# A change to a kernel

A Trainium2 kernel in raw Bass. Each change is traced through the code before it is run; then its result is given, and at the end why.

## The inputs

From the reference program:

~~~python
D_MODEL = 2048
BATCH = 1
SEQ = 256
DEPTH = 1
DEC_BATCH = 8
DEC_SEQ = 8
PAST_LEN = 2048
PAGE_SIZE = 128
N_HEADS = 16
N_KV = 4
HPG = N_HEADS // N_KV
HEAD_DIM = 64
ROPE_DIM = HEAD_DIM // 4
ROPE_THETA = 500000.0
BLOCK = 64
N_SEL = 16
WINDOW = 512
Q_BLOCK = 16
RW_HEADS = 16
RW_HEAD = 64
RW_DIM = RW_HEADS * RW_HEAD
LORA_W = 64
LORA_A = 64
LN_X_EPS = 64e-5
D_FF = 5632
CONV_W = 3
NORM_EPS = 1e-6
ATT_DIM = N_HEADS * HEAD_DIM
KV_COLS = 2 * N_KV * HEAD_DIM
SHIFT_COLS = 3 * RW_DIM + LORA_W + LORA_A
PROJ_SIZES = (ATT_DIM, KV_COLS, KV_COLS, KV_COLS, 3 * N_HEADS, SHIFT_COLS, 2 * D_MODEL)
RWKV_SIZES = (RW_DIM, RW_DIM, RW_DIM, LORA_W, LORA_A)
PROJ_COLS = ATT_DIM + 3 * KV_COLS + 3 * N_HEADS + SHIFT_COLS + 2 * D_MODEL
NEG = -1e30
kernel_name = 'nsa_rwkv7_convffn_hybrid_step'
~~~

The reference program's inputs, by name, type and shape:

~~~text
x_prompt: float32 [1, 256, 2048]
x_sample: float32 [8, 8, 2048]
cache_kv_cmp: float32 [1, 160, 128, 2, 4, 64]
cache_kv_sel: float32 [1, 160, 128, 2, 4, 64]
page_table: int32 [8, 16]
cache_kv_win: float32 [1, 8, 512, 2, 4, 64]
state_wkv: float32 [1, 8, 16, 64, 64]
state_shift: float32 [1, 8, 3200]
state_conv: float32 [1, 8, 2, 11264]
norm1_g: float32 [1, 2048]
w_in: float32 [1, 2048, 9904]
q_gain: float32 [1, 64]
k_gains: float32 [1, 3, 64]
w_cmp: float32 [1, 2, 64, 64]
mu_shift: float32 [1, 3200]
w0: float32 [1, 1024]
w_lora_w: float32 [1, 64, 1024]
a0: float32 [1, 1024]
w_lora_a: float32 [1, 64, 1024]
k_k: float32 [1, 1024]
k_a: float32 [1, 1024]
r_k: float32 [1, 1024]
ln_x_w: float32 [1, 1024]
ln_x_b: float32 [1, 1024]
w_branch_a: float32 [1, 1024, 2048]
w_branch_b: float32 [1, 1024, 2048]
w_out: float32 [1, 2048, 2048]
norm2_g: float32 [1, 2048]
w_up: float32 [1, 2048, 11264]
conv_w: float32 [1, 3, 11264]
conv_b: float32 [1, 11264]
w_down: float32 [1, 5632, 2048]
~~~

## The kernel

This version passes the check below. Parts that the changes do not touch are left out, as marked.

~~~python
from contextlib import ExitStack
import numpy as np
import concourse.bass as bass
from concourse import mybir
F32 = mybir.dt.float32
F32R = mybir.dt.float32r
I32 = mybir.dt.int32
ALU = mybir.AluOpType
ACT = mybir.ActivationFunctionType
AX = mybir.AxisListType
ds = bass.ds
DM = 2048
T = 256
DB = 8
TS = 8
# ... lines 16 to 19 left out
HPG = NH // NKV
# ... lines 21 to 23 left out
BLOCK = 64
NSEL = 16
WIN = 512
# ... lines 27 to 29 left out
DFF = 5632
EPS = 1e-6
NEG = -1e30
P = 128
NS = DB * TS
NT = T + NS
# ... lines 36 to 39 left out
C_SHIFT = C_GATE + 3 * NH
C_MERGE = C_SHIFT + SHIFT
KD = DM // P
NPG = PAST // PAGE
NBLK = PAST // BLOCK
TOK = [(0, 128), (128, 128), (256, 64)]
NP_BLK = T // BLOCK
CH = 16
WORK = 18680
RING = KD * NT + 3 * 4096
# ... lines 50 to 89 left out
    for size, top in ((CH, 128), (TS, 64)):
# ... lines 91 to 113 left out
        self.sem, self.names, self.cursor = sem, list(names), 0
    def done(self, name, ins):
        assert self.names[self.cursor] == name, (self.names[self.cursor], name)
        self.cursor += 1
        ins.then_inc(self.sem, 1)
    def turn(self):
        assert self.cursor == len(self.names), self.names[self.cursor:]
        self.cursor = 0
    def start(self, eng):
        eng.sem_inc(self.sem, 1)
    def at(self, name, turn=0):
# ... lines 125 to 129 left out
        self.eng, self.sem, self.n, self.base, self.before = eng, sem, 0, 0, None
# ... lines 131 to 140 left out
        self.base, self.n, self.before = 0, self.before + self.per * turns, None
class Parts:
    SLOTS, KG, COLS = 4, 4, 256
    def __init__(self, nc, scope, sems, name, granules):
        def sb(part, dt):
            return scope.enter_context(nc.sbuf_tensor(f"{name}_{part}", [P, self.SLOTS, self.KG, self.COLS], dt))
        self.nc = nc
        self.raw, self.hi, self.lo = sb("raw", F32), sb("hi", F32R), sb("lo", F32R)
        self.landed, self.rounded, self.split, self.used = sems["landed"], sems["rounded"], sems["split"], sems["used"]
        self.first = sems["count"]
        sems["count"] += granules
    def start_split(self, dve):
        if self.first == 0:
            dve.sem_inc(self.split, self.SLOTS)
    def start_use(self, pe):
        if self.first == 0:
            pe.sem_inc(self.used, self.SLOTS)
    def load(self, sp, at, j, src, n=256, before_dma=None):
        sp.wait_ge(self.split, at + (self.first + j + 1))
        if before_dma is not None:
            before_dma(sp)
        sp.dma_start(self.raw[:, j % 4, :, 0:n], src).then_inc(self.landed[j % 4], 16)
    def round(self, act, at, j, n=256):
        act.wait_ge(self.landed[j % 4], at * 4 + 16 * ((self.first + j) // 4 + 1))
        act.wait_ge(self.used, at + (self.first + j + 1))
        self.nc.scalar.copy(self.hi[:, j % 4, :, 0:n], self.raw[:, j % 4, :, 0:n]).then_inc(self.rounded, 1)
    def cut(self, dve, at, j, n=256):
        dve.wait_ge(self.rounded, at + (self.first + j + 1))
        self.nc.vector.tensor_tensor(self.lo[:, j % 4, :, 0:n], self.raw[:, j % 4, :, 0:n],
                                     self.hi[:, j % 4, :, 0:n].bitcast(F32), ALU.subtract).then_inc(self.split, 1)
    def ready(self, pe, at, j):
        pe.wait_ge(self.split, at + (self.first + j + 1 + self.SLOTS))
    def done(self, eng, at, j):
        eng.wait_ge(self.used, at + (self.first + j + 1 + self.SLOTS))
def build_layer(nc, a, o):
    top = ExitStack()
    with top:
        _layer(nc, a, o, top)
def _layer(nc, a, o, top):
    def sb(name, shape, dt=F32):
        return top.enter_context(nc.sbuf_tensor(name, shape, dt))
    def sem(name):
        return top.enter_context(nc.semaphore(name))
    def settled(eng):
        eng.sem_inc(passed, 1)
    const_in = sem("const_in")
    passed = sem("passed")
    cst = sb("cst", [P, NCONST])
    vecs = sb("vecs", [P, NVEC])
    conv = sb("conv", [P, 4, 88])
    gains = sb("gains", [P, 4, HD])
# ... lines 192 to 198 stand in the diff
    def ring_of(scope, name):
        return scope.enter_context(nc.sbuf_tensor(name, [P, RING], F32))[:, :]
    bank = [top.enter_context(nc.psum_tensor(f"bank{i}", [P, 512], F32)) for i in range(8)]
    def const(name, *shape):
        at, n = CONST[name]
        v = cst[:, at:at + n]
        if len(shape) == 2:
            v = v.rearrange("p (a b) -> p a b", b=shape[1])
        if len(shape) == 3:
            v = v.rearrange("p (a b c) -> p a b c", b=shape[1], c=shape[2])
        return v
    def vec(name, t):
        return vecs[:, VEC[name][0] + t:VEC[name][0] + t + 1]
    class Carve:
# ... lines 213 to 226 left out
    ident = const("ident")
    win_stores = sem("win_stores")
    def three_passes(out, wh, wl, xh, xl, weights_first, first, last):
        for n, (wp, xp) in enumerate(((wh, xh), (wh, xl), (wl, xh)) if weights_first else ((wh, xh), (wl, xh), (wh, xl))):
            lhs, rhs = (wp, xp) if weights_first else (xp, wp)
            ins = nc.tensor.matmul(out, lhs, rhs, start=first and n == 0, stop=last and n == 2)
        return ins
    def tile_pair(pe, parts, at, j, banks, nL, cols=(0, 1)):
# ... lines 235 to 240 left out
        last.then_inc(parts.used, 1)
    def norm_full(dve, k, full, gain, rstd, normed, lowered):
        if k >= 2:
            dve.wait_ge(lowered, k - 1)
        nc.vector.scalar_tensor_tensor(out=full[:, k % 2, :], in0=xT[:, k, :], scalar=vec(gain, k), in1=rstd,
                                       op0=ALU.mult, op1=ALU.mult).then_inc(normed, 1)
    def norm_low(dve, k, full, nL, halved, lowered):
        dve.wait_ge(halved, k + 1)
        nc.vector.tensor_tensor(nL[:, k, :], full[:, k % 2, :], nH[:, k, :].bitcast(F32), ALU.subtract).then_inc(lowered, 1)
    def norm_parts(dve, full, nL, gain, rstd, normed, halved, lowered):
        for k in range(KD):
            norm_full(dve, k, full, gain, rstd, normed, lowered)
            if k:
                norm_low(dve, k - 1, full, nL, halved, lowered)
        norm_low(dve, KD - 1, full, nL, halved, lowered)
    def norm_high(act, full, normed, halved):
        for k in range(KD):
            act.wait_ge(normed, k + 1)
            nc.scalar.copy(nH[:, k, :], full[:, k % 2, :]).then_inc(halved, 1)
    parts_sems = dict(landed=[sem(f"parts_landed{s}") for s in range(Parts.SLOTS)], rounded=sem("parts_rounded"),
                      split=sem("parts_split"), used=sem("parts_used"), count=0)
    products = ExitStack()
    nL = low_part(products, "n_lo_qkv")
    def load_and_norm():
# ... lines 265 to 268 left out
        sq = w(2, NT)
        rms = w(NT)
        rstd = w(NT)
        grow = w(4 * HD)
        full = w(2, NT)
        vec_in, x_in = sem("vec_in"), sem("x_in")
        vec_t, vec_got, x_t, x_got = sem("vec_t"), sem("vec_got"), sem("x_t"), sem("x_got")
        squared, summed, rooted, inverted, normed, halved, lowered = (
# ... lines 277 to 279 left out
            def _(sp):
                sp.dma_start(cst[:, :], a["shape_constants"]).then_inc(const_in, 16)
                for t, (t0, n) in enumerate(TOK):
                    src = a["x_prompt"][0, t0:t0 + n, :] if t < 2 else a["x_sample"].rearrange("b t d -> (b t) d")
                    sp.dma_start(xin[0:n, t, :], src).then_inc(x_in, 16)
# ... lines 285 to 342 left out
    def project_qkv():
# ... lines 344 to 347 left out
        parts = Parts(nc, products, parts_sems, "qkv", 44)
        made, taken, cleared, low_out = sem("qkv_made"), sem("qkv_taken"), sem("qkv_cleared"), sem("qkv_low_out")
        norm_sq, rooted, ready, stored = sem("qkv_sq"), sem("qkv_root"), sem("qkv_ready"), sem("qkv_stored")
        wv = a["w_in"].rearrange("l (k p) c -> p (l k) c", p=P)
# ... lines 352 to 355 left out
        with nc.Block() as block:
            @block.sync
            def _(sp):
                def store_rows(j):
# ... lines 360 to 362 left out
                    for t, (t0, n) in enumerate(TOK):
                        src = pkv[0:n, t, ATT + j * KVC:ATT + (j + 1) * KVC]
                        if t < 2:
                            dst = o["kv_%s_prompt" % name][0, 0, t0:t0 + n].rearrange("t c g d -> t (c g d)")
                            sp.dma_start(dst, src).then_inc(stored, 16)
                        elif name != "win":
                            dst = o["kv_%s_sample" % name].rearrange("l b t c g d -> (l b t) (c g d)")
                            sp.dma_start(dst, src).then_inc(stored, 16)
                        else:
                            for b in range(DB):
                                dst = o["kv_win_sample"][0, b, WIN - TS:WIN].rearrange("t c g d -> t (c g d)")
# ... lines 374 to 422 left out
            def _(pool):
                nc.gpsimd.memset(pkv[64:P, 2, :], 0.0).then_inc(cleared, 1)
                pool.dma_start(low_dram, nL[:, :, :]).then_inc(low_out, 16)
                pool.wait_ge(low_out, 16)
# ... lines 427 to 470 left out
    def prompt_setup():
# ... lines 472 to 477 left out
        zeroed, q_t, q_got, multiplied, sum_made, sum_got, kct, kcgot = (
            sem(f"ps_{n}") for n in ("zeroed", "q_t", "q_got", "mult", "sum_made", "sum_got", "kct", "kcgot"))
        with nc.Block() as block:
# ... lines 481 to 537 left out
            def _(pool):
                for t, (t0, n) in enumerate(TOK):
                    for gp in range(2):
                        src = pkv[0:n, t, gp * 512:gp * 512 + 512].rearrange("p (e h d) -> p h e d", e=2, d=HD)
                        dst = qp[0:n, t, gp * 512:gp * 512 + 512].rearrange("p (h e d) -> p h e d", e=2, d=HD)
                        nc.gpsimd.tensor_copy(dst, src).then_inc(permuted, 1)
                nc.gpsimd.memset(qrows[:, :, :, :], 0.0).then_inc(zeroed, 1)
            @block.vector
            def _(dve):
                dve.wait_ge(kc_in, 32)
                for t in range(2):
                    shape = [P, 2, NKV, HD]
                    nc.vector.tensor_tensor(prod[:, t, :].rearrange("p (c g d) -> p c g d", c=2, d=HD),
                                            pkv[:, t, ATT:ATT + KVC].rearrange("p (c g d) -> p c g d", c=2, d=HD),
                                            wcmp.unsqueeze(2).to_broadcast(shape), ALU.mult).then_inc(multiplied, 1)
# ... lines 553 to 556 left out
    def prompt_attention():
# ... lines 558 to 564 left out
        S = v(2, 2, T)
# ... lines 566 to 580 left out
        turned, copied = sem("pa_turned"), sem("pa_copied")
# ... lines 582 to 584 left out
        with nc.Block() as block:
# ... lines 586 to 672 left out
            def _(dve):
# ... lines 674 to 677 left out
                with dve.Fori(0, HPG) as h:
# ... lines 679 to 687 left out
                    for e in range(2):
                        ps = bank[2 + e][:, 0:32].rearrange("p (a e b c) -> p a e b c", a=2, e=2, b=2)[:, :, e]
                        dst = sc.rearrange("p (a e b) c -> p a e b c", e=2, b=2)[:, :, e]
# ... lines 691 to 707 left out
                    def out(u):
# ... lines 709 to 717 left out
                        dst = orow[:, qi, :].rearrange("p (g h d) -> p g h d", h=HPG, d=HD)[:, 2 * gp + e, ds(h, 1), :].rearrange("p a d -> p (a d)")
# ... lines 719 to 728 left out
    def sample_attention():
# ... lines 730 to 738 left out
        S = v2(PAST + TS)
# ... lines 740 to 746 left out
        slot = dict(s0=pages[0], s1=pages[1], s2=pages[2], s3=pages[3], w=pages[4], c0=pages[5], c1=more[0], c2=more[1], c3=more[2])
        landed = {n: sem(f"sa_landed_{n}") for n in slot}
# ... lines 749 to 759 left out
        with nc.Block() as block:
            @block.sync
            def _(sp):
                cmp_, sel_ = (a[n][0].rearrange("n t c g d -> n t (c g d)") for n in ("cache_kv_cmp", "cache_kv_sel"))
                def load(name, cache, b):
                    for j in range(4):
                        page = sp.value_load(table[0:1, ds(b * NPG + (4 * int(name[1]) + j), 1)].bitcast(I32), min_val=0, max_val=cache.shape[0] - 1)
                        sp.dma_start(slot[name][:, j:j + 1, :], cache[ds(page, 1), :, :].rearrange("n t c -> t n c")).then_inc(landed[name], 16)
# ... lines 768 to 1020 left out
    nL = low_part(products, "n_lo_shift")
# ... lines 1022 to 1033 left out
        ub = v(4, 1 + T + DB * (TS + 1))
        parts = Parts(nc, products, parts_sems, "shift", 52)
        taken, low_in = sem("sh_taken"), sem("sh_low_in")
        prev_in, prev_t, prev_got = sem("sh_prev_in"), sem("sh_prev_t"), sem("sh_prev_got")
        mixed, kept, zeroed = sem("sh_mixed"), sem("sh_kept"), sem("sh_zeroed")
        last_t, last_got, last_out = sem("sh_last_t"), sem("sh_last_got"), sem("sh_last_out")
        wv = a["w_in"].rearrange("l (k p) c -> p (l k) c", p=P)[:, :, C_SHIFT:C_MERGE]
# ... lines 1041 to 1090 left out
                def take_chunk(i, c):
                    parts.done(act, i * 16, 4 * c + 3)
                    for g in (2 * c, 2 * c + 1):
                        act.wait_ge(mixed, i * 8 + (g + 1))
                        act.wait_ge(kept, i * 8 + (g + 1))
                        take(g % 4, g % 4, prevT[:, ds(i * 8 + g, 1), :].rearrange("p a b -> p b a"))
                def turn(i, first):
                    for c in range(4):
                        for g in range(4 * c, 4 * c + 4):
                            parts.round(act, i * 16, g)
                        if c:
                            take_chunk(i, c - 1)
                        elif not first:
                            take_chunk(i - 1, 3)
# ... lines 1105 to 1152 left out
                def turn(i, first):
                    for c in range(4):
                        for g in range(4 * c, 4 * c + 4):
                            parts.cut(dve, i * 16, g)
                        if c:
                            mix_chunk(i, c - 1)
                        elif not first:
                            mix_chunk(i - 1, 3)
# ... lines 1161 to 1176 left out
        lora_in, tanhed, made, taken = sem("lr_in"), sem("lr_tanh"), sem("lr_made"), sem("lr_taken")
        with nc.Block() as block:
            @block.sync
            def _(sp):
                sp.dma_start(lora[0:64, :], a["w_lora_w"][0]).then_inc(lora_in, 16)
                sp.dma_start(lora[64:128, :], a["w_lora_a"][0]).then_inc(lora_in, 16)
# ... lines 1183 to 1194 left out
            def _(act):
                nc.scalar.activation(th[0:64, :], z[0:64, 24, :], ACT.Tanh).then_inc(tanhed, 1)
                for g in range(16):
                    t, e = g // 2, g % 2
                    act.wait_ge(made, g + 1)
                    nc.scalar.activation((rate if e else decay_in)[:, t, :], bank[g % 4][:, 0:NT], ACT.Sigmoid,
                                         bias=vec("a0" if e else "w0", t)).then_inc(taken, 1)
    low_rank()
    def recurrence():
        PAD = 3 * P
        v = Carve(ringflat)
        lw, lg, kk0, kk, k2, bb, bon, tmp = (v(NT) for _ in range(8))
        before, to_end = v(NT), v(NT)
# ... lines 1208 to 1219 left out
        S = v2(17, HD)
# ... lines 1221 to 1252 left out
        zeroed = sem("rw_zeroed")
# ... lines 1254 to 1260 left out
        with nc.Block() as block:
            @block.sync
            def _(sp):
                sp.sem_inc(state_out, 1)
                def load(p):
                    sp.wait_ge(PE2.sem, PE2.before(p))
                    for e in range(2):
                        src = a["state_wkv"][0, :, ds(p * 2 + e, 1), :, :].rearrange("b h v k -> v (b h) k")
                        sp.dma_start(srows[0:64, :, e * HD:(e + 1) * HD], src).then_inc(state_in, 16)
                def store(p):
                    sp.wait_ge(AC.sem, AC.at("out_p", p))
                    for e in range(2):
                        dst = o["wkv_prompt"][0, 0, ds(p * 2 + e, 1), :, :].rearrange("h v k -> v h k")
                        sp.dma_start(dst, orows[0:64, 0:1, e * HD:(e + 1) * HD]).then_inc(state_out, 16)
                        dst = o["wkv_sample"][0, :, ds(p * 2 + e, 1), :, :].rearrange("b h v k -> v (b h) k")
# ... lines 1276 to 1283 left out
            def _(pe):
# ... lines 1285 to 1294 left out
                def rows(p, n):
                    q, j = n // 3, n % 3
                    if n == 0:
                        pe.wait_ge(DV2.sem, DV2.at("ready", p))
# ... lines 1299 to 1464 left out
            def _(act):
# ... lines 1466 to 1479 left out
                def rows(p):
# ... lines 1481 to 1732 left out
    nL = low_part(products, "n_lo_merge")
    w = Carve(work, 8 * NT)
    mT = w(KD, NT)
    def merge():
# ... lines 1737 to 1739 left out
        parts = Parts(nc, products, parts_sems, "merge", 64)
        landed = [sem(f"mg_landed{i}") for i in range(2)]
        low_in, multiplied, gated, merged = sem("mg_low_in"), sem("mg_multiplied"), sem("mg_gated"), sem("mg_merged")
        wi = a["w_in"].rearrange("l (k p) c -> p (l k) c", p=P)[:, :, C_MERGE:]
        branch = [a[n].rearrange("l (k p) c -> p (l k) c", p=P) for n in ("w_branch_a", "w_branch_b")]
        with nc.Block() as block:
# ... lines 1746 to 1756 left out
            def _(pool):
                pool.dma_start(nL[:, :, :], low_dram).then_inc(low_in, 16)
            @block.tensor
            def _(pe):
# ... lines 1761 to 1763 left out
                with pe.Fori(0, 8) as i:
                    for s, src in enumerate((oT, yT)):
# ... lines 1766 to 1768 left out
                        pe.wait_ge(landed[s], i * 16 + 16)
                        for h in range(2):
# ... lines 1771 to 1773 left out
                            last.then_inc(multiplied, 1)
            @block.scalar
            def _(act):
# ... lines 1777 to 1781 left out
                def turn(i, first):
# ... lines 1783 to 1786 left out
                    for g in range(4, 8):
                        parts.round(act, i * 8, g)
                    gate(i, 0)
                act.sem_inc(gated, 4)
                turn(0, True)
                with act.Fori(1, 8) as i:
# ... lines 1793 to 1795 left out
            def _(dve):
                dve.sem_inc(merged, 2)
                parts.start_split(dve)
                own = Chain(dve, sem("mg_dve"))
                def merge_turn(i):
                    own.body(i, 4)
                    for h in range(2):
                        for s in range(2):
                            dve.wait_ge(gated, i * 4 + (2 * s + h + 1 + 4))
                            dve.wait_ge(multiplied, i * 4 + (2 * s + h + 1 + 4))
                            own(nc.vector.tensor_tensor(pr[:, 2 * s + h, :], sg[:, 2 * s + h, :], bank[4 + 2 * s + h][:, 0:NT], ALU.mult))
                        nc.vector.tensor_tensor(mT[:, ds(i * 2 + h, 1), :].rearrange("p a t -> p (a t)"), pr[:, h, :], pr[:, 2 + h, :], ALU.add).then_inc(merged, 1)
                    dve.wait_ge(merged, i * 2 + 4)
                def turn(i, first):
                    for g in range(4):
                        parts.cut(dve, i * 8, g)
                    if not first:
                        merge_turn(i - 1)
                    for g in range(4, 8):
                        parts.cut(dve, i * 8, g)
                turn(0, True)
                with dve.Fori(1, 8) as i:
                    turn(i, False)
# ... lines 1819 to 1839 stand in the diff
                        k = c % 2 * 8
                        sp.dma_start(slots[:, c], wv[:, k:k + 8, ds(i * 512 + c // 2 * 256, 256)]).then_inc(landed[c], 16)
# ... lines 1842 to 1847 stand in the diff
                        for h in range(2):
                            g = c // 2 * 2 + h
                            if c % 2 == 0:
                                pe.wait_ge(added, i * 4 + (g + 1))
                            for k in range(8):
                                last = nc.tensor.matmul(bank[g][:, 0:NT], slots[:, c, k, h * P:(h + 1) * P], mT[:, c % 2 * 8 + k, :],
                                                        start=c % 2 == 0 and k == 0, stop=c % 2 == 1 and k == 7)
                        last.then_inc(used, 1)
                pe.wait_ge(added, KD + 4)
                for k in range(KD):
                    pe.wait_ge(squared, k + 1)
                    nc.tensor.matmul(bank[0][:, 0:NT], const("ones"), sq[:, k % 2, :], start=k == 0, stop=k == KD - 1).then_inc(summed, 1)
            @block.vector
            def _(dve):
                dve.sem_inc(added, 4)
                with dve.Fori(0, 4) as i:
                    for g in range(4):
                        dve.wait_ge(used, i * 4 + (2 * (g // 2) + 2 + 4))
                        x = xT[:, ds(i * 4 + g, 1), :].rearrange("p a t -> p (a t)")
                        nc.vector.tensor_tensor(x, x, bank[g][:, 0:NT], ALU.add).then_inc(added, 1)
                dve.wait_ge(added, KD + 4)
                for k in range(KD):
                    if k >= 2:
# ... lines 1871 to 1904 stand in the diff
            return x[:, lo:lo + T], s[:, :, lo:lo + TS]
# ... lines 1906 to 1926 stand in the diff
                    for s in range(2):
                        for q in range(4):
                            last = nc.tensor.transpose(bank[6 + s][0:2 + 2 * DB, q * P:(q + 1) * P], tails[:, 4 * s + q, :], ident)
                    last.then_inc(turned, 1)
                def turn(i, first):
# ... lines 1932 to 1956 stand in the diff
                    for s in range(2):
                        nc.scalar.copy(trow[0:2 + 2 * DB, s, :], bank[6 + s][0:2 + 2 * DB, :]).then_inc(copied, 1)
                    act.wait_ge(copied, i * 2 + (2 + 1))
                    for s in range(2):
                        cols = ds(i * 512 + s * DFF, 512)
                        act.dma_start(o["conv_prompt"][0, 0, :, cols], trow[0:2, s, :]).then_inc(stored, 16)
                        act.dma_start(o["conv_sample"].rearrange("l b w c -> (l b w) c")[:, cols], trow[2:2 + 2 * DB, s, :]).then_inc(stored, 16)
                def turn(i, first):
                    for c in range(4):
# ... lines 1966 to 1977 stand in the diff
                        act.wait_ge(mixed, i * 8 + (g + 1))
                        act.wait_ge(kept, i * 8 + (g + 1))
                        s = ub[:, u, 2 + T:].rearrange("p (b t) -> p b t", t=TS + 2)
                        pr = prev[:, ds(i * 4 + (f + v * NF), 1), :].rearrange("p a (b j) -> p (a b) j", j=2)
                        nc.scalar.copy(s[:, :, 0:2], pr)
                        nc.scalar.copy(s[:, :, 2:], bank[u][:, T:NT].rearrange("p (b t) -> p b t", t=TS))
                        nc.scalar.copy(ub[:, u, 2:2 + T], bank[u][:, 0:T]).then_inc(taken, 1)
                    if c % 2 == 1:
# ... lines 1986 to 2002 stand in the diff
                        pool.wait_ge(turned, i + 1)
                        settled(pool)
                        u = g % 4
                        s = ub[:, u, 2 + T:].rearrange("p (b t) -> p b t", t=TS + 2)
                        dst = tails[:, 4 * v + f, :]
                        nc.gpsimd.tensor_copy(dst[:, 0:2], ub[:, u, T:T + 2])
# ... lines 2009 to 2028 stand in the diff
                        own(nc.vector.tensor_scalar(cp, p0, tap(0), tap(3), ALU.mult, ALU.add))
                        stt(out=cs, in0=s1, scalar=tap(1), in1=cs, op0=ALU.mult, op1=ALU.add)
                        own(stt(out=cp, in0=p1, scalar=tap(1), in1=cp, op0=ALU.mult, op1=ALU.add))
                        stt(out=cs, in0=s2, scalar=tap(2), in1=cs, op0=ALU.mult, op1=ALU.add)
                        stt(out=cp, in0=p2, scalar=tap(2), in1=cp, op0=ALU.mult, op1=ALU.add).then_inc(mixed, 1)
                    if c % 2 == 1:
                        dve.wait_ge(mixed, i * 8 + (2 * c + 2 + 4))
# ... lines 2036 to 2135 stand in the diff
          "w_up", "conv_w", "conv_b", "w_down"]
OUTPUTS = [("y_prompt", (1, T, DM)), ("y_sample", (DB, TS, DM)),
           ("kv_cmp_prompt", (1, 1, T, 2, NKV, HD)), ("kv_cmp_sample", (1, DB, TS, 2, NKV, HD)),
           ("kv_sel_prompt", (1, 1, T, 2, NKV, HD)), ("kv_sel_sample", (1, DB, TS, 2, NKV, HD)),
           ("kv_win_prompt", (1, 1, T, 2, NKV, HD)), ("kv_win_sample", (1, DB, WIN, 2, NKV, HD)),
           ("wkv_prompt", (1, 1, NH, HD, HD)), ("wkv_sample", (1, DB, NH, HD, HD)),
           ("shift_prompt", (1, 1, SHIFT)), ("shift_sample", (1, DB, SHIFT)),
           ("conv_prompt", (1, 1, 2, 2 * DFF)), ("conv_sample", (1, DB, 2, 2 * DFF))]
def kernel(**inputs):
    import concourse.bacc as bacc
    from concourse.bass_utils import run_bass_kernel_spmd
# ... lines 2147 to 2154 left out
~~~

## The check

Each version is built for the chip and then run in the instruction-level simulator with its race detector on. The run must end, and the outputs must be finite and agree with the reference within bounds. A version can fail by a data race, a semaphore race, a deadlock, NaN or inf, wrong values, a read of memory that it has not written, or a refusal by the build. The simulator fills memory that was never written with NaN and refuses most reads of bytes that still belong to an earlier tile.

## Change 1, to the kernel above

~~~diff
--- before.py
+++ after.py
@@ -192,7 +192,8 @@
     xT = sb("xT", [P, KD, NT])
     oT = sb("oT", [P, 8, NT])
     nH = sb("n_hi", [P, KD, NT], F32R)
-    work = sb("work", [P, WORK])
+    mixer = ExitStack()
+    work = mixer.enter_context(nc.sbuf_tensor("work", [P, WORK], F32))
     low_dram = nc.dram_tensor("n_lo_kept", (P, KD, NT), F32R, kind="Internal").ap()
     def low_part(scope, name):
         return scope.enter_context(nc.sbuf_tensor(name, [P, KD, NT], F32R))
@@ -1819,21 +1820,28 @@
                 merge_turn(7)
     merge()
     products.close()
-    ffn = ExitStack()
-    nL = low_part(ffn, "n_lo_ffn")
     output = ExitStack()
+    oflat = oT[:, :, :].rearrange("p a b -> p (a b)")
+    NF = DFF // P
+    prev = oflat[:, 0:2 * NF * 2 * DB].rearrange("p (a b) -> p a b", b=2 * DB)
+    rstd2 = oflat[:, 2 * NF * 2 * DB:2 * NF * 2 * DB + NT]
     def project_out():
         landed = [sem(f"wo_landed{i}") for i in range(4)]
         used, added = sem("wo_used"), sem("wo_added")
         squared, summed, rooted, inverted = sem("wo_squared"), sem("wo_summed"), sem("wo_rooted"), sem("wo_inverted")
-        normed, halved, lowered = sem("n2_normed"), sem("n2_halved"), sem("n2_lowered")
+        rows_in, rows_t, rows_got = sem("up_rows_in"), sem("up_rows_t"), sem("up_rows_got")
+        later = output.enter_context(nc.sbuf_tensor("rows_later", [P, 24 * P], F32))
+        rows = [work[0:2 * DB, 7680:11776], work[0:2 * DB, 11776:15872], later[0:2 * DB, :]]
+        GROUPS = (32, 32, 24)
         v = Carve(work, 0)
-        sq, rms, rstd, full = v(2, NT), v(NT), v(NT), v(2, NT)
+        sq, rms = v(2, NT), v(NT)
         wv = a["w_out"].rearrange("l (k p) c -> p (l k) c", p=P)
         slots = output.enter_context(nc.sbuf_tensor("ring_out", [P, 4, 8, 256], F32))
         with nc.Block() as block:
             @block.sync
             def _(sp):
+                for g, n in enumerate(GROUPS):
+                    sp.dma_start(rows[g], a["state_conv"].rearrange("l b w c -> (l b w) c")[:, 4096 * g:4096 * g + n * P]).then_inc(rows_in, 16)
                 with sp.Fori(0, 4) as i:
                     for c in range(4):
                         sp.wait_ge(used, i * 4 + (c + 1))
@@ -1842,6 +1850,11 @@
             @block.tensor
             def _(pe):
                 pe.sem_inc(used, 4)
+                pe.wait_ge(rows_in, 48)
+                for g, n in enumerate(GROUPS):
+                    for t in range(n):
+                        last = nc.tensor.transpose(bank[4 + g][:, 16 * t:16 * t + 16], rows[g][:, t * P:(t + 1) * P], ident[0:2 * DB, 0:2 * DB])
+                last.then_inc(rows_t, 1)
                 with pe.Fori(0, 4) as i:
                     for c in range(4):
                         pe.wait_ge(landed[c], i * 16 + 16)
@@ -1871,34 +1884,39 @@
                         dve.wait_ge(summed, k - 1)
                     nc.vector.tensor_tensor(sq[:, k % 2, :], xT[:, k, :], xT[:, k, :], ALU.mult).then_inc(squared, 1)
                 dve.wait_ge(rooted, 1)
-                nc.vector.reciprocal(rstd, rms).then_inc(inverted, 1)
-                dve.wait_ge(inverted, 1)
-                norm_parts(dve, full, nL, "norm2_g", rstd, normed, halved, lowered)
+                nc.vector.reciprocal(rstd2, rms).then_inc(inverted, 1)
             @block.scalar
             def _(act):
+                act.wait_ge(rows_t, 1)
+                for g, n in enumerate(GROUPS):
+                    nc.scalar.copy(prev[:, 32 * g:32 * g + n, :], bank[4 + g][:, 0:16 * n].rearrange("p (a b) -> p a b", b=16)).then_inc(rows_got, 1)
                 act.wait_ge(summed, KD)
                 nc.scalar.activation(rms, bank[0][:, 0:NT], ACT.Sqrt, bias=const("eps")[:, 0:1], scale=1.0 / DM).then_inc(rooted, 1)
-                norm_high(act, full, normed, halved)
     project_out()
     output.close()
-    w = Carve(work)
-    NF = DFF // P
-    gT = w(NF, NT)
-    def up_and_conv():
-        rows = work[0:2 * DB, 0:2 * DFF]
-        prev = w(2 * NF, 2 * DB)
-        UB = 2 + T + DB * (TS + 2)
-        ub = w(4, UB)
-        cb = w(4, NT)
-        ov = Carve(oT[:, :, :].rearrange("p a b -> p (a b)"))
-        tails = ov(8, 2 + 2 * DB)
-        trow = ov(2, 512)
-        parts = Parts(nc, ffn, parts_sems, "up", 16 * (NF // 4))
-        rows_in, rows_t, rows_got, zeroed = sem("up_rows_in"), sem("up_rows_t"), sem("up_rows_got"), sem("up_zeroed")
-        taken, tapped, mixed, active, done = sem("up_taken"), sem("up_tapped"), sem("up_mixed"), sem("up_active"), sem("up_done")
-        kept, turned, copied, stored = sem("up_kept"), sem("up_turned"), sem("up_copied"), sem("up_stored")
+    mixer.close()
+    nL = sb("n_lo_ffn", [P, KD, NT], F32R)
+    parts = Parts(nc, top, parts_sems, "ffn", 0)
+    PART = (24, 20)
+    gH = sb("g_hi", [P, PART[0], NT], F32R)
+    gL = sb("g_lo", [P, PART[0], NT], F32R)
+    ffn_work = sb("ffn_work", [P, 2800])
+    w = Carve(ffn_work)
+    UB = 2 + T + DB * (TS + 2)
+    ub = w(4, UB)
+    cb = w(4, NT)
+    tails = w(8, 2 + 2 * DB)
+    trow = oflat[:, 1408:1408 + 1024].rearrange("p (a b) -> p a b", b=512)
+    zeroed, normed, halved, lowered = sem("up_zeroed"), sem("n2_normed"), sem("n2_halved"), sem("n2_lowered")
+    taken, mixed, active = sem("up_taken"), sem("up_mixed"), sem("up_active")
+    multiplied, high, low = sem("up_multiplied"), sem("up_high"), sem("up_low")
+    kept, turned, copied, stored = sem("up_kept"), sem("up_turned"), sem("up_copied"), sem("up_stored")
+    up_own = sem("up_dve_own")
+    def up_and_conv(i0, i1):
+        begin = i0 == 0
         wv = a["w_up"].rearrange("l (k p) c -> p (l k) c", p=P)
-        NTURN = NF // 4
+        parts.first = parts_sems["count"] - 16 * i0
+        parts_sems["count"] += 16 * (i1 - i0)
         def seg(x, lo, n, width):
             base = 2 if width > TS else 0
             s = x[:, base + T:].rearrange("p (b t) -> p b t", t=width)
@@ -1906,21 +1924,14 @@
         with nc.Block() as block:
             @block.sync
             def _(sp):
-                sp.dma_start(rows, a["state_conv"].rearrange("l b w c -> (l b w) c")).then_inc(rows_in, 16)
-                with sp.Fori(0, NTURN) as i:
+                with sp.Fori(i0, i1) as i:
                     for g in range(16):
                         c, k = g // 4, g % 4 * 4
                         parts.load(sp, i * 16, g, wv[:, k:k + 4, ds(i * 512 + ((c // 2) * 256 + (c % 2) * DFF), 256)])
             @block.tensor
             def _(pe):
-                parts.start_use(pe)
-                pe.sem_inc(turned, 1)
-                pe.wait_ge(rows_in, 16)
-                for g in range(3):
-                    for t in range(32 * g, min(32 * g + 32, 2 * NF)):
-                        last = nc.tensor.transpose(bank[g][:, 16 * (t - 32 * g):16 * (t - 32 * g) + 16], rows[:, t * P:(t + 1) * P], ident[0:2 * DB, 0:2 * DB])
-                last.then_inc(rows_t, 1)
-                pe.wait_ge(rows_got, 3)
+                if begin:
+                    pe.sem_inc(turned, 1)
                 def tails_to_rows(i):
                     pe.wait_ge(kept, i * 8 + (8 + 4))
                     pe.wait_ge(copied, i * 2 + 1)
@@ -1932,25 +1943,27 @@
                     for c in range(4):
                         pe.wait_ge(taken, i * 8 + (2 * c + 2))
                         for g in range(4 * c, 4 * c + 4):
+                            if begin and first and c == 0:
+                                pe.wait_ge(lowered, 4 * g + 4)
                             tile_pair(pe, parts, i * 16, g, bank[2 * (c % 2):2 * (c % 2) + 2], nL)
                         if c == 1 and not first:
                             tails_to_rows(i - 1)
-                turn(0, True)
-                with pe.Fori(1, NTURN) as i:
+                turn(i0, True)
+                with pe.Fori(i0 + 1, i1) as i:
                     turn(i, False)
-                tails_to_rows(NTURN - 1)
+                tails_to_rows(i1 - 1)
             @block.scalar
             def _(act):
-                act.sem_inc(stored, 1)
-                act.sem_inc(taken, 4)
-                act.sem_inc(copied, 1)
-                own = Chain(act, sem("up_act_own"))
-                act.wait_ge(rows_t, 1)
-                for g in range(3):
-                    n = min(32, 2 * NF - 32 * g)
-                    nc.scalar.copy(prev[:, 32 * g:32 * g + n, :], bank[g][:, 0:16 * n].rearrange("p (a b) -> p a b", b=16)).then_inc(rows_got, 1)
-                act.wait_ge(rows_got, 3)
-                act.wait_ge(zeroed, 1)
+                if begin:
+                    act.sem_inc(stored, 1)
+                    act.sem_inc(taken, 4)
+                    act.sem_inc(copied, 1)
+                    norm_high(act, cb, normed, halved)
+                    act.wait_ge(zeroed, 1)
+                def high_part(i, f):
+                    for h in range(2):
+                        act.wait_ge(multiplied, i * 4 + (f + h + 1))
+                        nc.scalar.copy(gH[:, ds(i * 4 + (f + h - 4 * i0), 1), :], cb[:, h:h + 1, :]).then_inc(high, 1)
                 def rows_out(i):
                     act.wait_ge(turned, i + 2)
                     act.wait_ge(stored, i * 64 + 1)
@@ -1966,12 +1979,16 @@
                         for g in range(4 * c, 4 * c + 4):
                             parts.round(act, i * 16, g)
                         if c:
-                            take_chunk(i, c - 1)
+                            take_chunk(i, c - 1, first)
                         elif not first:
-                            take_chunk(i - 1, 3)
+                            take_chunk(i - 1, 3, first)
                         if c == 2 and not first:
                             rows_out(i - 1)
-                def take_chunk(i, c):
+                def take_chunk(i, c, first):
+                    if c == 2:
+                        high_part(i, 0)
+                    elif c == 0 and not first:
+                        high_part(i - 1, 2)
                     parts.done(act, i * 16, 4 * c + 3)
                     for g in (2 * c, 2 * c + 1):
                         f, v, u = c // 2 * 2 + g % 2, c % 2, g % 4
@@ -1986,17 +2003,19 @@
                         act.wait_ge(mixed, i * 8 + (2 * c + 4))
                         for h in range(2):
                             nc.scalar.activation(cb[:, h, :], cb[:, h, :], ACT.Silu).then_inc(active, 1)
-                turn(0, True)
-                with act.Fori(1, NTURN) as i:
+                turn(i0, True)
+                with act.Fori(i0 + 1, i1) as i:
                     turn(i, False)
-                take_chunk(NTURN - 1, 3)
-                rows_out(NTURN - 1)
-                act.wait_ge(stored, 64 * NTURN + 1)
+                take_chunk(i1 - 1, 3, False)
+                rows_out(i1 - 1)
+                high_part(i1 - 1, 2)
+                act.wait_ge(stored, 64 * i1 + 1)
             @block.gpsimd
             def _(pool):
-                pool.sem_inc(kept, 4)
-                nc.gpsimd.memset(ub[:, :, 0:2], 0.0).then_inc(zeroed, 1)
-                with pool.Fori(0, NTURN) as i:
+                if begin:
+                    pool.sem_inc(kept, 4)
+                    nc.gpsimd.memset(ub[:, :, 0:2], 0.0).then_inc(zeroed, 1)
+                with pool.Fori(i0, i1) as i:
                     for g in range(8):
                         f, v = g // 4 * 2 + g % 2, g // 2 % 2
                         pool.wait_ge(taken, i * 8 + (g + 1 + 4))
@@ -2009,20 +2028,31 @@
                         nc.gpsimd.tensor_copy(dst[:, 2:].rearrange("p (b j) -> p b j", j=2), s[:, :, TS:TS + 2]).then_inc(kept, 1)
             @block.vector
             def _(dve):
-                dve.sem_inc(mixed, 4)
-                dve.sem_inc(done, 2)
-                own = Chain(dve, sem("up_dve_own"))
+                own = Chain(dve, up_own)
                 stt = nc.vector.scalar_tensor_tensor
-                dve.wait_ge(zeroed, 1)
-                parts.start_split(dve)
-                def convolve(i, c):
+                if begin:
+                    dve.sem_inc(mixed, 4)
+                    dve.sem_inc(low, 2)
+                    norm_parts(dve, cb, nL, "norm2_g", rstd2, normed, halved, lowered)
+                    dve.wait_ge(lowered, KD)
+                    dve.wait_ge(zeroed, 1)
+                def low_part_of(i, f):
+                    for h in range(2):
+                        dve.wait_ge(high, i * 4 + (f + h + 1))
+                        t = ds(i * 4 + (f + h - 4 * i0), 1)
+                        nc.vector.tensor_tensor(gL[:, t, :], cb[:, h:h + 1, :], gH[:, t, :].bitcast(F32), ALU.subtract).then_inc(low, 1)
+                def convolve(i, c, first):
+                    if c == 2:
+                        low_part_of(i, 0)
+                    elif c == 0 and not first:
+                        low_part_of(i - 1, 2)
                     own.body(i * 4 + c, 4)
                     for g in (2 * c, 2 * c + 1):
                         f, v, u = c // 2 * 2 + g % 2, c % 2, g % 4
                         dve.wait_ge(taken, i * 8 + (g + 1 + 4))
                         def tap(j):
                             return conv[:, j, ds(i * 4 + (f + v * NF), 1)]
-                        dve.wait_ge(done, i * 4 + (f + 1))
+                        dve.wait_ge(low, i * 4 + (c // 2 * 2 + 2))
                         cp, cs = cb[:, u, 0:T], cb[:, u, T:NT].rearrange("p (b t) -> p b t", t=TS)
                         (p0, s0), (p1, s1), (p2, s2) = (seg(ub[:, u], j, T, TS + 2) for j in range(3))
                         nc.vector.tensor_scalar(cs, s0, tap(0), tap(3), ALU.mult, ALU.add)
@@ -2036,100 +2066,133 @@
                         for h in range(2):
                             f = c // 2 * 2 + h
                             dve.wait_ge(active, i * 4 + (f + 1))
-                            nc.vector.tensor_tensor(gT[:, ds(i * 4 + f, 1), :].rearrange("p a t -> p (a t)"), cb[:, h, :], cb[:, 2 + h, :], ALU.mult).then_inc(done, 1)
+                            nc.vector.tensor_tensor(cb[:, h, :], cb[:, h, :], cb[:, 2 + h, :], ALU.mult).then_inc(multiplied, 1)
                 def turn(i, first):
                     for c in range(4):
                         for g in range(4 * c, 4 * c + 4):
                             parts.cut(dve, i * 16, g)
                         if c:
-                            convolve(i, c - 1)
+                            convolve(i, c - 1, first)
                         elif not first:
-                            convolve(i - 1, 3)
-                turn(0, True)
-                with dve.Fori(1, NTURN) as i:
+                            convolve(i - 1, 3, first)
+                turn(i0, True)
+                with dve.Fori(i0 + 1, i1) as i:
                     turn(i, False)
-                convolve(NTURN - 1, 3)
-    up_and_conv()
-    ffn.close()
-    def down():
-        landed = [sem(f"dn_landed{i}") for i in range(4)]
-        used, made, added, turned, copied, stored = (sem(f"dn_{n}") for n in ("used", "made", "added", "turned", "copied", "stored"))
-        v = Carve(work, NF * NT)
-        yrow = v(2, 3, 256)
+                convolve(i1 - 1, 3, False)
+                low_part_of(i1 - 1, 2)
+    def down(part, per_turn, turns):
+        final = part == 1
+        KG = PART[part] // 4
+        K0 = PART[0] * part
+        added = sem(f"dn_added{part}")
+        if final:
+            rows_t, rows_got, y_out = sem("dn_rows_t"), sem("dn_rows_got"), sem("dn_y_out")
+        yo = oT[:, 0:4, :]
+        yrow = Carve(ffn_work)(2, 3, 256)
         wv = a["w_down"].rearrange("l (k p) c -> p (l k) c", p=P)
-        KQ = NF // 4
-        slots = top.enter_context(nc.sbuf_tensor("ring_down", [P, 4, KQ, 256], F32))
-        slot = [slots[:, c] for c in range(4)]
+        parts.first = parts_sems["count"]
+        parts_sems["count"] += KG * 8
+        N = KG * per_turn
         with nc.Block() as block:
             @block.sync
             def _(sp):
-                with sp.Fori(0, 4) as i:
-                    for u in range(2):
-                        for c in range(4):
-                            sp.wait_ge(used, i * 8 + (4 * u + c + 1))
-                            sp.dma_start(slot[c], wv[:, KQ * c:KQ * (c + 1), ds(i * 512 + u * 256, 256)]).then_inc(landed[c], 16)
+                with sp.Fori(0, turns) as i:
+                    for g in range(N):
+                        k = K0 + g % KG * 4
+                        parts.load(sp, i * N, g, wv[:, k:k + 4, ds(i * (per_turn * 256) + g // KG * 256, 256)])
+            @block.tensor
+            def _(pe):
+                if final:
+                    pe.sem_inc(rows_t, 4)
+                def to_rows(i, c):
+                    for h in range(2):
+                        pe.wait_ge(added, i * (2 * per_turn) + (2 * c + h + 1 + 4))
+                        pe.wait_ge(rows_got, i * (4 * per_turn) + (4 * c + 2 * h + 2))
+                        for t, (t0, n) in enumerate(TOK):
+                            last = nc.tensor.transpose(bank[4 + 2 * (c % 2) + h][0:n, t * P:(t + 1) * P], yo[:, 2 * (c % 2) + h, t0:t0 + n], ident)
+                        last.then_inc(rows_t, 1)
+                def turn(i, first):
+                    for c in range(per_turn):
+                        pe.wait_ge(added, i * (2 * per_turn) + (2 * c + 2))
+                        for q in range(KG):
+                            g = c * KG + q
+                            parts.ready(pe, i * N, g)
+                            for h in range(2):
+                                for kk in range(4):
+                                    k = 4 * q + kk
+                                    cols = slice(h * P, (h + 1) * P)
+                                    last = three_passes(bank[2 * (c % 2) + h][:, 0:NT], parts.hi[:, g % 4, kk, cols], parts.lo[:, g % 4, kk, cols],
+                                                        gH[:, k, :], gL[:, k, :], True, k == 0, k == 4 * KG - 1)
+                            last.then_inc(parts.used, 1)
+                        if final:
+                            if c:
+                                to_rows(i, c - 1)
+                            elif not first:
+                                to_rows(i - 1, per_turn - 1)
+                turn(0, True)
+                with pe.Fori(1, turns) as i:
+                    turn(i, False)
+                if final:
+                    to_rows(turns - 1, per_turn - 1)
             @block.scalar
             def _(act):
-                act.sem_inc(copied, 8)
-                act.sem_inc(stored, 48)
-                with act.Fori(0, 4) as i:
-                    for u in range(2):
-                        act.wait_ge(stored, i * 96 + (48 if u else 48))
-                        for h in range(2):
-                            act.wait_ge(turned, i * 4 + (2 * u + h + 1 + 4))
-                            b = bank[4 + 2 * u + h]
-                            nc.scalar.copy(yrow[:, u, 0:2, h * P:(h + 1) * P], b[:, 0:256].rearrange("p (a b) -> p a b", b=P)).then_inc(copied, 1)
-                            nc.scalar.copy(yrow[0:64, u, 2, h * P:(h + 1) * P], b[0:64, 256:384]).then_inc(copied, 1)
-                        act.wait_ge(copied, i * 8 + (4 * u + 4 + 8))
-                        cols = ds(i * 512 + u * 256, 256)
-                        for t, (t0, n) in enumerate(TOK):
-                            dst = o["y_prompt"][0, t0:t0 + n, cols] if t < 2 else o["y_sample"].rearrange("b t d -> (b t) d")[:, cols]
-                            act.dma_start(dst, yrow[0:n, u, t, :]).then_inc(stored, 16)
-                act.wait_ge(stored, 96 * 4 + 48)
-            @block.tensor
-            def _(pe):
-                pe.sem_inc(used, 4)
-                pe.sem_inc(turned, 4)
-                def to_rows(i, u):
+                def out(i, c):
+                    u = c % 2
+                    act.wait_ge(y_out, i * (48 * per_turn) + (48 * c + 48))
                     for h in range(2):
-                        pe.wait_ge(added, i * 4 + (2 * u + h + 1 + 4))
-                        pe.wait_ge(copied, i * 8 + (4 * u + 2 * h + 2))
-                        for t, (t0, n) in enumerate(TOK):
-                            last = nc.tensor.transpose(bank[4 + 2 * u + h][0:n, t * P:(t + 1) * P], yo[:, 2 * u + h, t0:t0 + n], ident)
-                        last.then_inc(turned, 1)
+                        act.wait_ge(rows_t, i * (2 * per_turn) + (2 * c + h + 1 + 4))
+                        b = bank[4 + 2 * u + h]
+                        nc.scalar.copy(yrow[:, u, 0:2, h * P:(h + 1) * P], b[:, 0:256].rearrange("p (a b) -> p a b", b=P)).then_inc(rows_got, 1)
+                        nc.scalar.copy(yrow[0:64, u, 2, h * P:(h + 1) * P], b[0:64, 256:384]).then_inc(rows_got, 1)
+                    act.wait_ge(rows_got, i * (4 * per_turn) + (4 * c + 4 + 8))
+                    cols = ds(i * (256 * per_turn) + c * 256, 256)
+                    for t, (t0, n) in enumerate(TOK):
+                        dst = o["y_prompt"][0, t0:t0 + n, cols] if t < 2 else o["y_sample"].rearrange("b t d -> (b t) d")[:, cols]
+                        act.dma_start(dst, yrow[0:n, u, t, :]).then_inc(y_out, 16)
                 def turn(i, first):
-                    for u in range(2):
-                        pe.wait_ge(added, i * 4 + (2 * u + 2))
-                        for c in range(4):
-                            if c == 1:
-                                if u == 1:
-                                    to_rows(i, 0)
-                                elif not first:
-                                    to_rows(i - 1, 1)
-                            pe.wait_ge(landed[c], i * 32 + 16 * (u + 1))
-                            for h in range(2):
-                                for k in range(KQ):
-                                    last = nc.tensor.matmul(bank[2 * u + h][:, 0:NT], slot[c][:, k, h * P:(h + 1) * P], gT[:, KQ * c + k, :],
-                                                            start=c == 0 and k == 0, stop=c == 3 and k == KQ - 1)
-                                last.then_inc(made, 1)
-                            pe.wait_ge(made, i * 16 + (8 * u + 2 * c + 2))
-                            pe.sem_inc(used, 1)
+                    for c in range(per_turn):
+                        for g in range(c * KG, (c + 1) * KG):
+                            parts.round(act, i * N, g)
+                        if final and (c >= 2 or not first):
+                            out(i if c >= 2 else i - 1, c - 2 if c >= 2 else per_turn + c - 2)
+                if final:
+                    act.sem_inc(rows_got, 8)
+                    act.sem_inc(y_out, 48)
                 turn(0, True)
-                with pe.Fori(1, 4) as i:
+                with act.Fori(1, turns) as i:
                     turn(i, False)
-                to_rows(3, 1)
+                if final:
+                    out(turns - 1, per_turn - 2)
+                    out(turns - 1, per_turn - 1)
+                    act.wait_ge(y_out, 48 * 8 + 48)
             @block.vector
             def _(dve):
                 dve.sem_inc(added, 4)
-                with dve.Fori(0, 4) as i:
-                    for u in range(2):
-                        for h in range(2):
-                            dve.wait_ge(made, i * 16 + (8 * u + 7 + h))
-                            x = xT[:, ds(i * 4 + 2 * u + h, 1), :].rearrange("p a t -> p (a t)")
-                            dve.wait_ge(turned, i * 4 + (2 * u + h + 1))
-                            nc.vector.tensor_tensor(yo[:, 2 * u + h, :], x, bank[2 * u + h][:, 0:NT], ALU.add).then_inc(added, 1)
-    yo = oT[:, 0:4, :]
-    down()
+                def add(i, c):
+                    parts.done(dve, i * N, (c + 1) * KG - 1)
+                    for h in range(2):
+                        x = xT[:, ds(i * (2 * per_turn) + (2 * c + h), 1), :].rearrange("p a t -> p (a t)")
+                        dst = x
+                        if final:
+                            dst = yo[:, 2 * (c % 2) + h, :]
+                            dve.wait_ge(rows_t, i * (2 * per_turn) + (2 * c + h + 1))
+                        nc.vector.tensor_tensor(dst, x, bank[2 * (c % 2) + h][:, 0:NT], ALU.add).then_inc(added, 1)
+                def turn(i, first):
+                    for c in range(per_turn):
+                        for g in range(c * KG, (c + 1) * KG):
+                            parts.cut(dve, i * N, g)
+                        if c:
+                            add(i, c - 1)
+                        elif not first:
+                            add(i - 1, per_turn - 1)
+                turn(0, True)
+                with dve.Fori(1, turns) as i:
+                    turn(i, False)
+                add(turns - 1, per_turn - 1)
+    up_and_conv(0, PART[0] // 4)
+    down(0, 2, 4)
+    up_and_conv(PART[0] // 4, NF // 4)
+    down(1, 4, 2)
 INPUTS = ["x_prompt", "x_sample", "cache_kv_cmp", "cache_kv_sel", "page_table", "cache_kv_win", "state_wkv",
           "state_shift", "state_conv", "norm1_g", "w_in", "q_gain", "k_gains", "w_cmp", "mu_shift", "w0", "w_lora_w",
           "a0", "w_lora_a", "k_k", "k_a", "r_k", "ln_x_w", "ln_x_b", "w_branch_a", "w_branch_b", "w_out", "norm2_g",
~~~

### Trace

1. The hunks, in order.
 - `work` moves from `sb` to a `mixer` scope.
 - After merge, `prev` and `rstd2` become views of `oT` (`oflat`). `project_out` loses the second norm and gains three state_conv loads (`rows_in`), transposes into banks 4 to 6 (`rows_t`) and copies to `prev`.
 - `mixer.close()`, then new top tensors: `n_lo_ffn`, Parts "ffn", `g_hi`, `g_lo`, `ffn_work`. Semaphores are made once.
 - `up_and_conv(i0, i1)` runs twice. The norm moves into its first run with `full` = `cb`. The product stays in `cb`, then `high` and `low` split it into gH/gL.
 - `down(part, per_turn, turns)` uses Parts and three passes. Part 0 adds into `xT`, part 1 goes to `yo`, banks 4 to 7, `yrow` and the outputs.

2. Space. Common: xT 20480, oT 10240, nH 20480, conv 1408, gains 1024, sum 53632 bytes, plus cst and vecs. Before: + work 74720 + RING 17408*4 = 69632 gives 197984. After: 53632 + nL 20480 + Parts 3*16384 = 49152 + gH 30720 + gL 30720 + ffn_work 11200 = 195904. The new peak lies 2080 bytes below one that already fits. During `project_out` work coexists with 32768 + 12288, less than RING. `output` and `products` are closed before `mixer`, so the frees nest. Semaphores in this part: 28 before, 23 now.

3. `project_out` buffers. sq and rms take work[0:960]. mT sits at 2560 to 7680. rows[0] is 7680:11776 and rows[1] is 11776:15872, below 18680. Column groups 4096, 4096, 3072 add up to 11264 = 2*DFF. Does a transpose read a partial load? `pe.wait_ge(rows_in, 48)` asks for all three DMAs in full. 32 transposes * 16 columns = 512, one bank. The matmuls use banks 0 to 3, so ACT's reads of 4 to 6 share no bank. `rows_t` is on the last transpose, and the Trainium skill (TensorE page) states that matmuls complete in program order. oT has no other access in this block.

4. rstd2 is oflat[1408:1728], while trow is oflat[1408:2432]: they overlap. Can `rows_out(0)` overwrite rstd2 before the norm reads it? rows_out(0) waits `turned`, hence `kept`, `taken`, and the matmuls of turn 0. Those wait `lowered, 4 * g + 4`, 16 at g = 3. Lowered 16 follows halved 16, which follows normed 16, the last read of rstd2. Ordered. prev ends at 1408 and is outside trow.

5. The norm in `cb`. norm_full(k) with k >= 2 waits lowered k-1, which also implies ACT's copy of slot k-2. PE's tile g needs k = 4g..4g+3, and `lowered >= 4g+4` covers nH and nL. DVE waits `lowered, KD` before any cut or convolve write to cb. ACT runs norm_high without waiting on anything DVE does after the norm. No cycle.

6. Parts counts. Earlier stages: 44+52+64 = 160, with split and used both 4 ahead. up(0,6): first 160, 96 granules, count 256. down(0): KG 6, N 12, 4 turns, 48, count 304. up(6,11): first = 304-96 = 208; at i = 6 `at` = 96, giving 304. It adds 80: 384. down(1): KG 5, N 20, 2 turns, 40. Every base is a multiple of 4, so slot j%4 and the landed count `at*4 + 16*((first+j)//4+1)` agree. First load: split >= 161 with 164 present; at i = 6: 305 with 308. The omitted `start_*` calls did nothing with first != 0.

7. Counters across the gap. After six turns: taken 52, mixed 52, kept 52, turned 7, copied 13, stored 385, low 26, high 24, multiplied 24. At i = 6: PE asks taken 50, tails_to_rows copied 13, pool turned 7, rows_out stored 385, convolve low 26. All match. `up_own` holds 6*4*4 = 96, with two `own` per g and two g per chunk. body(24, 4) should give 96; the body of Chain.body is left out, but the looped turns of the old code already passed the absolute index i*4+c, and the printed lines show nothing contrary. ub's two zero columns survive, because ACT writes from column 2 and yrow is written only in the final part.

8. Product and split. Chunk 1 of turn i: ACT applies Silu to cb[0:2], DVE multiplies in place and raises multiplied to 4i+2. ACT's next chunk rounds granules 12..15, then high_part(i,0) waits 4i+1 and 4i+2. DVE cuts 12..15 and then low_part_of waits high. Could round 15 block? It needs granule 11 used. PE chunk 2 needs two real takes, and DVE cut 11 precedes convolve(i,1). It advances.
 Writes to cb: chunk 2 asks low 4i+4, which with the initial 2 means both f = 0 splits; each low follows its high, so ACT's read has ended. Chunk 0 of the next turn asks 4(i+1)+2, all four. cb[2:4] is last read by the multiply, which precedes those lows. At a run's end `high_part(i1-1, 2)` and `low_part_of(i1-1, 2)` close the tail; the first turn skips the i-1 pair by `first`.

9. Indices. gH index i*4+f+h-4*i0: part 0 at i = 5 gives 23; part 1 gives 0 at i = 6, 4 at i = 7 and 19 at i = 10. conv, prev, w_up and the output columns keep absolute i. Operands of the gL subtract are all [P,1,NT], the same dtypes as norm_low. UB = 338: ub 1352 + cb 1280 + tails 144 = 2776 <= 2800.

10. `down`, part 0. Granule g loads k = (g%6)*4, columns i*512 + (g//6)*256. The matmul group starts at k = 0 and stops at k = 23, with h = 0 and 1 in different banks, so one start does not clear the other's bits. PE asks added 4i+2c+2 with 4 initial: the bank pair of two chunks ago is emptied. DVE's add waits used of the chunk's last granule. DVE issues the cuts of chunk c before add(c-1), and PE's chunk c needs only add(c-2). No cycle. xT is changed after its last norm read.

11. `down`, part 1. K0 = 24, k reaches 44. PE: chunk c, then to_rows(c-1). For c' = 2, h = 0 it asks rows_got 10 = 8+2, the first two copies of out(0). DVE add(2), h = 0 asks rows_t 5 = 4+1, to_rows(0) h = 0. ACT's out(c-2) follows the rounds of c; those rounds need PE in chunk c, which needs to_rows(c-2), whose inputs are out(c-4) and add(c-2), both earlier. On i = 1, chunks 0 and 1 run out(0,2) and out(0,3). y_out is asked for 48 more per chunk, always in full, so yrow is free. The last wait is 48*8+48 = 432. yo overlaps prev, which is dead after the second up run, and trow's stores were waited by `stored, 64 * i1 + 1`.

12. Reuse of the freed work by the raw loads happens in a later Block. The old code already read nL across a Block edge after an unwaited last `lowered`, and the new DMAs into work were waited by rows_in. `rows_got` is now waited by nobody; `prev`, which its copies fill, is read only in later Blocks, on the same footing.

13. No fault was found. The riskiest new access is the in-place product in cb, re-read by ACT and DVE before the next convolution; `dve.wait_ge(low, i * 4 + (c // 2 * 2 + 2))` closes it. The remaining doubt lies in Chain and the allocator, partly unseen. The expectation is a pass.

Verdict before the run: it passes the check (chance of passing: 88 in 100).

### Result

The version passed the check.

## Why change 1 passed

A near version failed with a semaphore race:

~~~text
SemaphoreRace: Activation (I-17782) waits for semaphore $239 dn_y_out >= 144, which can be met by Activation (I-17732) (incremented it to 112), Activation (I-17733) (incremented it to 128), Activation (I-17734) (incremented it to 144) and also by Activation (I-17758) (incremented it to 160), Activation (I-17759) (incremented it to 176), Activation (I-17760) (incremented it to 192): on hardware the wait may pass after either.
~~~

From that version to this one:

~~~diff
--- before.py
+++ after.py
@@ -2158,5 +2158,5 @@
                 if final:
                     act.sem_inc(rows_got, 8)
-                    act.sem_inc(y_out, 96)
+                    act.sem_inc(y_out, 48)
                 turn(0, True)
                 with act.Fori(1, turns) as i:
@@ -2165,5 +2165,5 @@
                     out(turns - 1, per_turn - 2)
                     out(turns - 1, per_turn - 1)
-                    act.wait_ge(y_out, 48 * 8 + 96)
+                    act.wait_ge(y_out, 48 * 8 + 48)
             @block.vector
             def _(dve):
~~~

The tight spot is the output half of `yrow`. Each `out(i, c)` issues three stores on `y_out`, 16 each, while later copies refill `yrow[:, u]` with `u = c % 2`.

The line `act.wait_ge(y_out, i * (48 * per_turn) + (48 * c + 48))`, with the start value `act.sem_inc(y_out, 48)`, asks for 48 + 48c. That is the start plus every store of every earlier chunk. For c = 2 it asks 144 = 48 + 96, so the stores of chunks 0 and 1 must all have landed and no other increment can be in flight.

The near version started at 96. The same wait for 144 then needed only 48 more, while both chunks' stores could be outstanding. The message lists exactly these: 112, 128, 144, or 160, 176, 192. The first three match the stores of `out(0, 0)` and the last three those of `out(0, 1)`, and only `out(0, 2)` waits for 144. Chunk 1's increments could satisfy it while a store of chunk 0 still reads the half about to be overwritten.

The deciding rule is the checker's, applied in the message: a wait must not be satisfiable by an increment it did not count, unless that increment is ordered after the wait or after the increments it counted. The Trainium skill's DMA page gives the hardware ground: two DMAs in flight on one semaphore can fill each other's count.

The trace in hindsight. The forecast was right. Step 11 decided the pair's point with "always in full" and the end value 432; step 13 named another access, in `cb`, as the riskiest.

One false count, step 2: "28 before, 23 now". The printed lines make 38 before (13 in `project_out`, 15 in `up_and_conv`, 10 in `down`) and 33 after (13, 15, 5). The drop of 5 stands. Step 3 also says that `oT` has no other access in the `project_out` block, but DVE writes `rstd2`, a view of `oT`, there; its columns 1408 to 1728 lie past `prev`, so nothing follows from the slip.

Step 7 rested on the left-out body of `Chain.body`, step 12 on what a Block edge orders, and step 6 on no left-out user of `parts_sems`. The passing run settles these doubts for the simulator only.

To carry over. When a change rebuilds a double-buffered store loop on one DMA semaphore, set the start value against each wait: the wait should equal the start plus all increments issued so far, except any that are ordered after the increments it counts. Leaving one chunk's stores outstanding, with nothing ordering them after an earlier chunk's, lets them stand in for that earlier chunk's.
